# A change to a kernel

A Trainium2 kernel in Tile for eight cores. Each change is traced through the code before it is run; then its result is given, and at the end why.

## The inputs

From the reference program:

~~~python
D_MODEL = 1024
BATCH = 1
SEQ = 512
DEPTH = 1
ATTN_HEADS = 8
ATTN_HEAD_DIM = D_MODEL // 16
ATTN_WIDTH = ATTN_HEADS * ATTN_HEAD_DIM
RET_HEADS = 4
RET_HEAD_DIM = D_MODEL // 8
RET_WIDTH = RET_HEADS * RET_HEAD_DIM
MIX_WIDTH = ATTN_WIDTH + RET_WIDTH
N_IN_SLICES = 7
MOBA_BLOCK = 256
MOBA_TOPK = 3
Q_BLOCK = 128
RET_CHUNK = 256
REL_BUCKETS = 32
REL_MAX_DIST = 128
ROPE_BASE = 10000.0
N_GROUPS = 4
EXPERTS_PER_GROUP = 8
N_EXPERTS = N_GROUPS * EXPERTS_PER_GROUP
D_EXPERT = D_MODEL // 2
TOP_K_INNER = 2
ALPHA = (2.0 * DEPTH) ** 0.25
BETA = (8.0 * DEPTH) ** -0.25
LN_EPS = 1e-5
kernel_name = "hymba_moba_retnet_hmoe_deepnorm"
_drawn_inputs = setup_float32
def setup_float32(seed: int = 0) -> dict:
    key = jax.random.key(0)
    ks = jax.random.split(key, 16)
    f32 = jnp.float32
    x = jax.random.normal(ks[0], (BATCH, SEQ, D_MODEL), f32)
    w_in = jax.random.normal(ks[1], (DEPTH, D_MODEL, N_IN_SLICES * ATTN_WIDTH), f32) * D_MODEL ** -0.5
    col = jnp.arange(N_IN_SLICES * ATTN_WIDTH) // ATTN_WIDTH
    v_cols = (col == 2) | (col == 5)
    w_in = w_in * jnp.where(v_cols, BETA, 1.0).astype(f32)
    attn_out_gain = 1.0 + 0.02 * jax.random.normal(ks[2], (DEPTH, ATTN_WIDTH), f32)
    rel_bias_table = 0.5 * jax.random.normal(ks[3], (REL_BUCKETS, ATTN_HEADS), f32)
    w_out = jax.random.normal(ks[4], (DEPTH, MIX_WIDTH, D_MODEL), f32) * MIX_WIDTH ** -0.5 * BETA
    ln1_g = 1.0 + 0.02 * jax.random.normal(ks[5], (DEPTH, D_MODEL), f32)
    ln1_b = 0.02 * jax.random.normal(ks[6], (DEPTH, D_MODEL), f32)
    w_router_group = jax.random.normal(ks[7], (DEPTH, D_MODEL, N_GROUPS), f32) * D_MODEL ** -0.5
    b_router_group = 0.01 * jax.random.normal(ks[8], (DEPTH, N_GROUPS), f32)
    w_router_expert = jax.random.normal(ks[9], (DEPTH, D_MODEL, N_EXPERTS), f32) * D_MODEL ** -0.5
    b_router_expert = 0.01 * jax.random.normal(ks[10], (DEPTH, N_EXPERTS), f32)
    w_gate_up = jax.random.normal(ks[11], (DEPTH, N_EXPERTS, D_MODEL, 2 * D_EXPERT), f32) * D_MODEL ** -0.5 * BETA
    w_down = jax.random.normal(ks[12], (DEPTH, N_EXPERTS, D_EXPERT, D_MODEL), f32) * D_EXPERT ** -0.5 * BETA
    ln2_g = 1.0 + 0.02 * jax.random.normal(ks[13], (DEPTH, D_MODEL), f32)
    ln2_b = 0.02 * jax.random.normal(ks[14], (DEPTH, D_MODEL), f32)
    return {"x": x, "w_in": w_in, "attn_out_gain": attn_out_gain, "rel_bias_table": rel_bias_table,
            "w_out": w_out, "ln1_g": ln1_g, "ln1_b": ln1_b, "w_router_group": w_router_group,
            "b_router_group": b_router_group, "w_router_expert": w_router_expert,
            "b_router_expert": b_router_expert, "w_gate_up": w_gate_up, "w_down": w_down,
            "ln2_g": ln2_g, "ln2_b": ln2_b}
def setup_float32(seed=0):
    import zlib
    import numpy as np
    out = dict(_drawn_inputs(seed))
    spreads = {}
    factors = {'attn_out_gain': 23.628,
     'ln1_b': 2.678,
     'b_router_group': 63.271,
     'b_router_expert': 56.269,
     'ln2_g': 7.446,
     'ln2_b': 7.87}
    for name, (base, spread) in spreads.items():
        noise = np.random.default_rng([zlib.crc32(name.encode()), seed]).standard_normal(out[name].shape)
        drawn = base * np.exp(spread * noise) if base else spread * noise
        out[name] = __import__('jax').numpy.asarray(drawn.astype(out[name].dtype))
    for name, factor in factors.items():
        out[name] = (out[name] * factor).astype(out[name].dtype)
    return out
def setup_inputs():
    return {k: jnp.asarray(v).astype(jnp.bfloat16) for k, v in setup_float32(0).items()}
~~~

## The kernel

This version passes the check below. Lines that stand in the diff are not repeated here, as marked.

~~~python
import math
import numpy as np
import ml_dtypes
import concourse.bass as bass
from concourse import mybir
BF = mybir.dt.bfloat16
F32 = mybir.dt.float32
U32 = mybir.dt.uint32
I32 = mybir.dt.int32
ALU = mybir.AluOpType
ACT = mybir.ActivationFunctionType
AX = mybir.AxisListType
ET = mybir.EngineType
GROUPS = [list(range(8))]
ALPHA = 2.0 ** 0.25
# ... lines 16 to 26 stand in the diff
    c["ident"] = np.eye(128, dtype=np.float32).astype(bf)
    c["anti"] = np.eye(128, dtype=np.float32)[::-1].copy().astype(bf)
    half = 64
    inv = 10000.0 ** (-np.arange(half, dtype=np.float64) / half)
    ang = np.arange(512, dtype=np.float64)[None, :] * inv[:, None]
    cos = np.cos(ang)
    sin = np.sin(ang)
    rope = np.zeros((128, 2, 512), np.float64)
    rope[:64, 0] = cos
    rope[64:, 0] = cos
    rope[:64, 1] = sin
# ... lines 38 to 49 stand in the diff
    dist = 255 - np.arange(384)
    n = np.maximum(dist, 0)
    nf = np.maximum(n, 1).astype(np.float32)
    large = 16 + (np.log(nf / np.float32(16)) / np.float32(math.log(128 / 16)) * np.float32(16)).astype(np.int32)
    large = np.minimum(large, 31)
    bucket = np.where(n < 16, n, large)
    oh = np.zeros((32, 384), np.float32)
    oh[bucket, np.arange(384)] += 1.0
    oh[31] -= 1.0
    c["boh"] = oh.astype(bf)
    c["bmask"] = np.where(dist < 0, NEG, 0.0).astype(np.float32)[None, :]
    pair = np.zeros((128, 128), np.float32)
    for a in range(128):
        for b in range(128):
            if a % 64 == b % 64:
                pair[a, b] = 1.0
    c["pair"] = pair
    tri = np.zeros((128, 2, 128), np.float32)
    for a in range(128):
        for b in range(128):
            if a // 64 == b // 64:
                tri[a, 1, b] = 1.0
# ... lines 72 to 78 stand in the diff
    out = outs[0]
    V, S, T, G = nc.vector, nc.scalar, nc.tensor, nc.gpsimd
    cst = {k: nc.inline_tensor(v, name="c_" + k) for k, v in _consts().items()}
    pid = nc.partition_id()
    x = ins["x"][0]
    win = ins["w_in"][0].rearrange("(k p) (s c) -> p k s c", p=128, s=7)
    with tc.sbuf_pool(name="sb", bufs=1) as sb, tc.psum_pool(name="ps", bufs=8) as pp, \
            tc.sbuf_pool(name="wk", bufs=2) as wk:
        def bank(dt=F32):
            n = 512 if dt == F32 else 1024
            return pp.tile([128, n], dt, name="bank", tag="bank")
# ... lines 90 to 162 stand in the diff
        V.tensor_tensor(out=urow[:], in0=pv[0:1, 0:384], in1=bmask[:], op=ALU.add)
        udr = nc.dram_tensor("u_scratch", [1, 384], BF)
        G.dma_start(out=udr[:, :], in_=urow[:])
# ... lines 166 to 171 stand in the diff
            for k in range(8):
                T.transpose(pt[:, 128 * k:128 * k + 128], x4[:, i, 128 * k:128 * k + 128], ident[:])
            src = pt[:].rearrange("p (k t) -> p k t", k=8)
            if i % 2 == 0:
                V.tensor_copy(xT[:, :, 128 * i:128 * i + 128], src)
            else:
                S.copy(xT[:, :, 128 * i:128 * i + 128], src)
        pqk = bank()
        for k in range(8):
            T.matmul(pqk[:], lhsT=wqk[:, k].rearrange("p a b -> p (a b)"), rhs=xT[:, k], start=(k == 0), stop=(k == 7))
        qT = sb.tile([64, 512], BF, name="qT")
        kT = sb.tile([64, 512], BF, name="kT")
        S.mul(qT[:], pqk[0:64, :], 0.125)
        V.tensor_copy(kT[:], pqk[64:128, :])
        vv = sb.tile([128, 4, 128], BF, name="vv")
        snd = sb.tile([128, 4, 192], BF, name="snd")
        th = sb.tile([128, 4, 64], F32, name="th")
        for i in range(4):
            pvv = bank()
            for k in range(8):
                T.matmul(pvv[:, 0:192], lhsT=xT[:, k, 128 * i:128 * i + 128],
                         rhs=wv[:, k].rearrange("p a b -> p (a b)"), start=(k == 0), stop=(k == 7))
            V.tensor_copy(vv[:, i], pvv[:, 0:128])
            S.activation(th[:, i], pvv[:, 128:192], ACT.Tanh, scale=0.5)
            V.tensor_scalar(th[:, i], th[:, i], 0.5, 0.5, op0=ALU.mult, op1=ALU.add)
            V.tensor_tensor(out=snd[:, i, 128:192], in0=th[:, i], in1=pvv[:, 128:192], op=ALU.mult)
        rT = []
        for j in range(2):
# ... lines 200 to 209 stand in the diff
            V.tensor_tensor(out=b[64:128], in0=raw[0:64], in1=rope[0:64, 1], op=ALU.mult)
            V.tensor_tensor(out=r[:], in0=a[:], in1=b[:], op=ALU.add)
            rT.append(r)
        rqT, rkT = rT
        for i in range(4):
            n = 128 * (i + 1)
            ps = bank()
            T.matmul(ps[:, 0:n], lhsT=qT[:, 128 * i:128 * i + 128], rhs=kT[:, 0:n], start=True, stop=False)
            if i == 0:
                T.matmul(ps[:, 0:128], lhsT=anti[:], rhs=toe[:, 128:256], start=False, stop=True)
            else:
                T.matmul(ps[:, n - 256:n], lhsT=anti[:], rhs=toe[:], start=False, stop=True)
            nm = wk.tile([128, 1], F32, name="nm")
            V.tensor_reduce(out=nm[:], in_=ps[:, 0:n], axis=AX.X, op=ALU.max, negate=True)
            pe = wk.tile([128, 512], BF, name="pe")
            rs = wk.tile([128, 1], F32, name="rs")
            S.activation(pe[:, 0:n], ps[:, 0:n], ACT.Exp, bias=nm[:], scale=1.0, accum_out=rs[:])
            V.reciprocal(rs[:], rs[:])
            ptp = bank(BF)
            for j in range(i + 1):
                T.transpose(ptp[:, 128 * j:128 * j + 128], pe[:, 128 * j:128 * j + 128], ident[:])
            pts = wk.tile([128, 512], BF, name="pts")
            V.tensor_copy(pts[:, 0:n], ptp[:, 0:n])
            po = bank()
            for j in range(i + 1):
                T.matmul(po[:, 0:64], lhsT=pts[:, 128 * j:128 * j + 128], rhs=vv[:, j, 0:64], start=(j == 0), stop=(j == i))
            V.tensor_scalar(snd[:, i, 0:64], po[:, 0:64], rs[:], None, op0=ALU.mult)
        sT = []
        for j in range(4):
            n = 512 - 128 * j
            ps = bank()
            T.matmul(ps[:, 0:n], lhsT=rkT[:, 128 * j:128 * j + 128], rhs=rqT[:, 128 * j:512], start=True, stop=True)
            st = sb.tile([128, n], BF, name=f"sT{j}")
            V.scalar_tensor_tensor(out=st[:, 0:128], in0=ps[:, 0:128], scalar=dec[:, j:j + 1], in1=causal[:],
                                   op0=ALU.mult, op1=ALU.mult)
            if n > 128:
                S.activation(st[:, 128:n], ps[:, 128:n], ACT.Copy, scale=dec[:, j:j + 1])
            sT.append(st)
        for i in range(4):
            po = bank()
            for j in range(i + 1):
# ... lines 251 to 263 stand in the diff
        V.tensor_scalar(ssq[:], ssq[:], 1.0 / 512, EPS, op0=ALU.mult, op1=ALU.add)
        G.tensor_tensor(out=ssq[:], in0=ssq[:], in1=mhalf[0:64, 0:1], op=ALU.pow)
# ... lines 266 to 272 stand in the diff
            V.bn_aggr(mv[:, h], st6[:, h])
        rstd = sb.tile([64, 4], F32, name="rstd")
        V.tensor_scalar(rstd[:], mv[:, :, 1], EPS, None, op0=ALU.add)
        G.tensor_tensor(out=rstd[:], in0=rstd[:], in1=mhalf[0:64, :], op=ALU.pow)
        rn = sb.tile([64, 4, 128], F32, name="rn", tag="r_")
        for h in range(4):
            V.tensor_scalar(rn[:, h], retc[:, h], mv[:, h, 0:1], rstd[:, h:h + 1], op0=ALU.subtract, op1=ALU.mult)
        V.tensor_tensor(out=cat[:, 512:1024].rearrange("p (r f) -> p r f", r=8),
                        in0=rn[:].rearrange("p h (r f) -> p (h r) f", r=2), in1=rcv[:, :, 128:192], op=ALU.mult)
        pct = bank(BF)
        for k in range(8):
            T.transpose(pct[:, 64 * k:64 * k + 64], cat[:, 128 * k:128 * k + 128], ident[0:64, 0:64])
        catT = sb.tile([128, 8, 64], BF, name="catT")
        for k in range(4):
            V.tensor_tensor(out=catT[:, k], in0=pct[:, 64 * k:64 * k + 64],
                            in1=gain[:, k:k + 1].to_broadcast([128, 64]), op=ALU.mult)
        S.copy(catT[:, 4:8].rearrange("p k t -> p (k t)"), pct[:, 256:512])
        pm = bank()
        for k in range(8):
            for h in range(2):
                T.matmul(pm[64 * h:64 * h + 64, :], lhsT=catT[:, k], rhs=wo[:, k, 512 * h:512 * h + 512],
                         start=(k == 0), stop=(k == 7))
        def layer_norm(src, add, g, b, tag):
            r = sb.tile([128, 512], F32, name="r_" + tag, tag="r_")
            st = sb.tile([128, 2], F32, name="st_" + tag, tag="st_")
            V.scalar_tensor_tensor(out=r[:], in0=src[:], scalar=ALPHA, in1=add[:], op0=ALU.mult, op1=ALU.add,
                                   accum_out=st[:, 0:1])
            j2 = sb.tile([128, 512], F32, name="j_" + tag, tag="j_")
            S.activation(j2[:], r[:], ACT.Square, accum_out=st[:, 1:2])
            pst = bank()
            T.matmul(pst[:, 0:2], lhsT=pairm[:], rhs=st[:], start=True, stop=True)
            mm = sb.tile([128, 2], F32, name="mm_" + tag, tag="mm_")
            V.tensor_scalar(mm[:], pst[:, 0:2], 1.0 / 1024, None, op0=ALU.mult)
            var = sb.tile([128, 1], F32, name="var_" + tag, tag="var_")
            V.tensor_tensor(out=var[:], in0=mm[:, 0:1], in1=mm[:, 0:1], op=ALU.mult)
            V.scalar_tensor_tensor(out=var[:], in0=mm[:, 1:2], scalar=EPS, in1=var[:], op0=ALU.add, op1=ALU.subtract)
            G.tensor_tensor(out=var[:], in0=var[:], in1=mhalf[:, 0:1], op=ALU.pow)
            V.tensor_scalar(r[:], r[:], mm[:, 0:1], var[:], op0=ALU.subtract, op1=ALU.mult)
            V.tensor_tensor(out=r[:], in0=r[:], in1=g[:], op=ALU.mult)
            o = sb.tile([128, 512], BF, name="o_" + tag)
            V.tensor_tensor(out=o[:], in0=r[:], in1=b[:], op=ALU.add)
            return o
        hb = layer_norm(xown, pm, lnp["ln1_g"], lnp["ln1_b"], "ln1")
        pht = bank(BF)
        for c in range(4):
            T.transpose(pht[:, 128 * c:128 * c + 128], hb[:, 128 * c:128 * c + 128], ident[:])
        hT = sb.tile([128, 4, 128], BF, name="hT")
        V.tensor_copy(hT[:].rearrange("p c t -> p (c t)"), pht[:, 0:512])
        plg = bank()
        for o in range(2):
            for kk in range(8):
                h, c = kk // 4, kk % 4
                T.matmul(plg[64 * o:64 * o + 64, 0:36], lhsT=hT[:, c, 64 * h:64 * h + 64], rhs=wrt[:, kk],
                         start=(kk == 0), stop=(kk == 7))
        lg = sb.tile([128, 40], F32, name="lg")
# ... lines 328 to 335 stand in the diff
        V.max_index(gi8[:], g8[:], lg[:, 0:8])
        gif = sb.tile([128, 1], F32, name="gif")
        V.tensor_copy(gif[:], gi8[:, 0:1])
        ngm = sb.tile([128, 1], F32, name="ngm")
        V.tensor_scalar(ngm[:], g8[:, 0:1], -1.0, None, op0=ALU.mult)
        gex = sb.tile([128, 4], F32, name="gex")
        gsum = sb.tile([128, 1], F32, name="gsum")
        S.activation(gex[:], lg[:, 0:4], ACT.Exp, bias=ngm[:], scale=1.0, accum_out=gsum[:])
        pen = sb.tile([128, 4], F32, name="pen")
        V.tensor_scalar(pen[:], iota32[:, 0:4], gif[:], NEG, op0=ALU.not_equal, op1=ALU.mult)
        el = sb.tile([128, 4, 8], F32, name="el")
        V.tensor_tensor(out=el[:], in0=lg[:, 8:40].rearrange("p (g e) -> p g e", g=4),
                        in1=pen[:].unsqueeze(2).to_broadcast([128, 4, 8]), op=ALU.add)
        e8 = sb.tile([128, 8], F32, name="e8")
        ei8 = sb.tile([128, 8], U32, name="ei8")
        elf = el[:].rearrange("p g e -> p (g e)")
        V.max(e8[:], elf)
        V.max_index(ei8[:], e8[:], elf)
        eif = sb.tile([128, 2], F32, name="eif")
        V.tensor_copy(eif[:], ei8[:, 0:2])
        dd = sb.tile([128, 1], F32, name="dd")
        V.tensor_tensor(out=dd[:], in0=e8[:, 1:2], in1=e8[:, 0:1], op=ALU.subtract)
        ex = sb.tile([128, 1], F32, name="ex")
        S.activation(ex[:], dd[:], ACT.Exp)
        den = sb.tile([128, 1], F32, name="den")
        V.scalar_tensor_tensor(out=den[:], in0=ex[:], scalar=1.0, in1=gsum[:], op0=ALU.add, op1=ALU.mult)
        w1 = sb.tile([128, 1], F32, name="w1")
        V.reciprocal(w1[:], den[:])
        w2 = sb.tile([128, 1], F32, name="w2")
        V.tensor_tensor(out=w2[:], in0=w1[:], in1=ex[:], op=ALU.mult)
        W = sb.tile([128, 32], F32, name="W")
        W2 = sb.tile([128, 32], F32, name="W2")
        V.tensor_scalar(W[:], iota32[:], eif[:, 0:1], w1[:], op0=ALU.is_equal, op1=ALU.mult)
        V.tensor_scalar(W2[:], iota32[:], eif[:, 1:2], w2[:], op0=ALU.is_equal, op1=ALU.mult)
# ... lines 370 to 497 stand in the diff
~~~

## The check

Each version is built for the chip and then run in the instruction-level simulator with its race detector on. The run must end, and the outputs must be finite and agree with the reference within bounds. A version can fail by a data race, a semaphore race, a deadlock, NaN or inf, wrong values, a read of memory that it has not written, or a refusal by the build. The simulator fills memory that was never written with NaN and refuses most reads of bytes that still belong to an earlier tile. Tile gives a tile its slot at its first write; tiles of one tag take their slots in the order in which the code first writes them, while other ready work may be reordered; a deadlock over slots is found when the kernel is built.

## Change 1, to the kernel above

~~~diff
--- before.py
+++ after.py
@@ -16,11 +16,7 @@
 EPS = 1e-5
 NEG = -1.0e30
 def input_shard_spec():
-    eight = ("core_a", "core_b", "hbm")
-    return {
-        "w_gate_up": (None, eight, None, None),
-        "w_down": (None, eight, None, None),
-    }
+    return {}
 def _consts():
     bf = ml_dtypes.bfloat16
     c = {}
@@ -38,12 +34,13 @@
     rope[64:, 1] = -sin
     c["rope"] = rope.astype(np.float32).astype(bf)
     gam = 1.0 - np.exp(np.linspace(math.log(1.0 / 32), math.log(1.0 / 512), 4))
-    dec = np.zeros((8, 128, 8), np.float64)
+    dec = np.zeros((8, 128, 9), np.float64)
     t = np.arange(512).reshape(4, 128)
     for core in range(8):
         g = gam[core // 2]
         dec[core, :, 0:4] = (g ** (-(t - 256.0)) * (128.0 ** -0.5)).T
         dec[core, :, 4:8] = (g ** (t - 256.0)).T
+        dec[core, :, 8] = core
     c["decay"] = dec.astype(np.float32)
     kk = np.arange(128)
     c["causal"] = (kk[None, :] >= kk[:, None]).astype(np.float32).astype(bf)
@@ -72,7 +69,8 @@
                 if a < b:
                     tri[a, 0, b] = 1.0
     c["tri"] = tri.astype(bf)
-    c["iota"] = np.broadcast_to(np.arange(64, dtype=np.float32)[None, :], (128, 64)).copy()
+    c["iota"] = np.broadcast_to(np.arange(32, dtype=np.float32)[None, :], (128, 32)).copy()
+    c["iota1"] = np.broadcast_to(np.arange(1, 129, dtype=np.float32)[None, :], (128, 128)).astype(bf)
     return c
 def kernel(tc, ins, outs):
     nc = tc.nc
@@ -90,73 +88,27 @@
         def bcast(ap, n):
             return bass.AP(ap.tensor, ap.offset, [[0, n], [1, ap.shape[-1]]])
         ident = sb.tile([128, 128], BF, name="ident")
+        tabc = sb.tile([32, 1], BF, name="tabc")
+        def cload(name, shape, dt, eng=None):
+            t = sb.tile(shape, dt, name="k_" + name, tag="k_" + name)
+            (eng or S).dma_start(out=t[:], in_=cst[name][tuple(slice(None) for _ in shape)])
+            return t
+        x4 = sb.tile([128, 4, 1024], BF, name="x4", tag="bigA")
+        nc.sync.dma_start(out=tabc[:], in_=ins["rel_bias_table"][:, bass.ds(pid, 1)])
+        boh = cload("boh", [32, 384], BF)
+        bmask = cload("bmask", [1, 384], F32)
         S.dma_start(out=ident[:], in_=cst["ident"][:, :])
-        x4 = sb.tile([128, 4, 1024], BF, name="x4", tag="bigA")
         for i in range(4):
             S.dma_start(out=x4[:, i], in_=x[128 * i:128 * (i + 1), :])
-        wqk = sb.tile([128, 8, 2, 64], BF, name="wqk")
+        wqk = sb.tile([128, 8, 2, 64], BF, name="wqk", tag="wqk")
         wv = sb.tile([128, 8, 3, 64], BF, name="wv", tag="t4b")
         wr = sb.tile([128, 8, 2, 128], BF, name="wr", tag="t4a")
         for j, s in enumerate((0, 1)):
             nc.sync.dma_start(out=wqk[:, :, j], in_=win[:, :, s, bass.ds(pid * 64, 64)])
-        tabc = sb.tile([32, 1], BF, name="tabc")
-        nc.sync.dma_start(out=tabc[:], in_=ins["rel_bias_table"][:, bass.ds(pid, 1)])
         for j, s in enumerate((2, 5, 6)):
             nc.sync.dma_start(out=wv[:, :, j], in_=win[:, :, s, bass.ds(pid * 64, 64)])
         for j, s in enumerate((3, 4)):
             nc.sync.dma_start(out=wr[:, :, j], in_=win[:, :, s, bass.ds((pid // 2) * 128, 128)])
-        dec = sb.tile([128, 8], F32, name="dec")
-        nc.sync.dma_start(out=dec[:], in_=cst["decay"][bass.ds(pid, 1)].rearrange("o p f -> (o p) f"))
-        def cload(name, shape, dt):
-            t = sb.tile(shape, dt, name="k_" + name)
-            nc.sync.dma_start(out=t[:], in_=cst[name][tuple(slice(None) for _ in shape)])
-            return t
-        boh = cload("boh", [32, 384], BF)
-        bmask = cload("bmask", [1, 384], F32)
-        anti = cload("anti", [128, 128], BF)
-        rope = cload("rope", [128, 2, 512], BF)
-        causal = cload("causal", [128, 128], BF)
-        pairm = cload("pair", [128, 128], F32)
-        tri = cload("tri", [128, 2, 128], BF)
-        iota = cload("iota", [128, 64], F32)
-        wo = sb.tile([128, 8, 1024], BF, name="wo")
-        nc.sync.dma_start(out=wo[:], in_=ins["w_out"][0].rearrange("(k p) d -> p k d", p=128))
-        xo = x.rearrange("(i r a) (h f) -> r h a i f", i=4, r=8, h=2)
-        xown = sb.tile([128, 512], BF, name="xown")
-        for h in range(2):
-            nc.sync.dma_start(out=xown[64 * h:64 * h + 64],
-                              in_=xo[bass.ds(pid, 1), h].rearrange("r a i f -> (r a) i f"))
-        gain = sb.tile([128, 4], BF, name="gain")
-        nc.sync.dma_start(out=gain[:], in_=ins["attn_out_gain"][0].rearrange("(k p) -> p k", p=128))
-        lnp = {}
-        for nm in ("ln1_g", "ln1_b", "ln2_g", "ln2_b"):
-            t = sb.tile([128, 512], BF, name="p_" + nm)
-            for h in range(2):
-                nc.sync.dma_start(out=t[64 * h:64 * h + 64],
-                                  in_=bcast(ins[nm][0:1, 512 * h:512 * h + 512], 64))
-            lnp[nm] = t
-        wrt = sb.tile([128, 8, 36], BF, name="wrt")
-        nc.sync.dma_start(out=wrt[:, :, 0:4], in_=ins["w_router_group"][0].rearrange("(k p) e -> p k e", p=128))
-        nc.sync.dma_start(out=wrt[:, :, 4:36], in_=ins["w_router_expert"][0].rearrange("(k p) e -> p k e", p=128))
-        brt = sb.tile([128, 36], BF, name="brt")
-        nc.sync.dma_start(out=brt[:, 0:4], in_=bcast(ins["b_router_group"][0:1, :], 128))
-        nc.sync.dma_start(out=brt[:, 4:36], in_=bcast(ins["b_router_expert"][0:1, :], 128))
-        gu = [sb.tile([128, 8, 1024], BF, name=f"gu{e}") for e in range(4)]
-        dn = [sb.tile([128, 4, 1024], BF, name=f"dn{e}") for e in range(4)]
-        chain = []
-        def paced(o, i):
-            d = nc.sync.dma_start(out=o, in_=i)
-            if len(chain) >= 2:
-                tc.add_manual_dep(d.ins, chain[-2].ins.name,
-                                  mybir.DependencyInfo(mybir.DependencyClass.Sync, mybir.DependencyReason.DATA),
-                                  reason="pace")
-            chain.append(d)
-        for e in range(4):
-            wg = ins["w_gate_up"][0, e].rearrange("(k p) f -> p k f", p=128)
-            wd = ins["w_down"][0, e].rearrange("(k p) f -> p k f", p=128)
-            paced(gu[e][:, 0:4], wg[:, 0:4])
-            paced(gu[e][:, 4:8], wg[:, 4:8])
-            paced(dn[e][:], wd)
         pv = bank()
         T.matmul(pv[0:1, 0:384], lhsT=tabc[:], rhs=boh[:], start=True, stop=True)
         urow = sb.tile([1, 384], BF, name="urow")
@@ -166,6 +118,57 @@
         toe = sb.tile([128, 256], BF, name="toe")
         base = udr[:, :]
         G.dma_start(out=toe[:], in_=bass.AP(base.tensor, base.offset, [[1, 128], [1, 256]]))
+        anti = cload("anti", [128, 128], BF)
+        rope = cload("rope", [128, 2, 512], BF)
+        causal = cload("causal", [128, 128], BF)
+        dec = sb.tile([128, 9], F32, name="dec")
+        nc.sync.dma_start(out=dec[:], in_=cst["decay"][bass.ds(pid, 1)].rearrange("o p f -> (o p) f"))
+        chain = []
+        def paced(o, i, depth=3):
+            d = nc.sync.dma_start(out=o, in_=i)
+            if len(chain) >= depth:
+                tc.add_manual_dep(d.ins, chain[-depth].ins.name,
+                                  mybir.DependencyInfo(mybir.DependencyClass.Sync, mybir.DependencyReason.DATA),
+                                  reason="pace")
+            chain.append(d)
+        wo = sb.tile([128, 8, 1024], BF, name="wo", tag="big16")
+        wov = ins["w_out"][0].rearrange("(k p) d -> p k d", p=128)
+        for q in range(4):
+            paced(wo[:, 2 * q:2 * q + 2], wov[:, 2 * q:2 * q + 2])
+        xo = x.rearrange("(i r a) (h f) -> r h a i f", i=4, r=8, h=2)
+        xown = sb.tile([128, 512], BF, name="xown")
+        for h in range(2):
+            nc.sync.dma_start(out=xown[64 * h:64 * h + 64],
+                              in_=xo[bass.ds(pid, 1), h].rearrange("r a i f -> (r a) i f"))
+        gain = sb.tile([128, 4], BF, name="gain")
+        G.dma_start(out=gain[:], in_=ins["attn_out_gain"][0].rearrange("(k p) -> p k", p=128))
+        lnp = {}
+        for nm in ("ln1_g", "ln1_b", "ln2_g", "ln2_b"):
+            t = sb.tile([128, 512], BF, name="p_" + nm)
+            for h in range(2):
+                G.dma_start(out=t[64 * h:64 * h + 64], in_=bcast(ins[nm][0:1, 512 * h:512 * h + 512], 64))
+            lnp[nm] = t
+        wrt = sb.tile([128, 8, 36], BF, name="wrt")
+        G.dma_start(out=wrt[:, :, 0:4], in_=ins["w_router_group"][0].rearrange("(k p) e -> p k e", p=128))
+        G.dma_start(out=wrt[:, :, 4:36], in_=ins["w_router_expert"][0].rearrange("(k p) e -> p k e", p=128))
+        brt = sb.tile([128, 36], BF, name="brt")
+        G.dma_start(out=brt[:, 0:4], in_=bcast(ins["b_router_group"][0:1, :], 128))
+        G.dma_start(out=brt[:, 4:36], in_=bcast(ins["b_router_expert"][0:1, :], 128))
+        pairm = cload("pair", [128, 128], F32, nc.sync)
+        tri = cload("tri", [128, 2, 128], BF, nc.sync)
+        iota = cload("iota", [128, 32], F32, nc.sync)
+        iota1 = cload("iota1", [128, 128], BF, nc.sync)
+        gu = [sb.tile([128, 8, 1024], BF, name=f"gu{e}") for e in range(4)]
+        dn = [sb.tile([128, 4, 1024], BF, name=f"dn{e}") for e in range(4)]
+        def load_expert(g, d, idx):
+            wg = ins["w_gate_up"][0, bass.ds(idx, 1)].rearrange("o (k p) f -> p (o k) f", p=128)
+            wd = ins["w_down"][0, bass.ds(idx, 1)].rearrange("o (k p) f -> p (o k) f", p=128)
+            for q in range(4):
+                paced(g[:, 2 * q:2 * q + 2], wg[:, 2 * q:2 * q + 2])
+            for q in range(2):
+                paced(d[:, 2 * q:2 * q + 2], wd[:, 2 * q:2 * q + 2])
+        for e in range(4):
+            load_expert(gu[e], dn[e], pid * 4 + e)
         xT = sb.tile([128, 8, 512], BF, name="xT", tag="bigB")
         for i in range(4):
             pt = bank(BF)
@@ -200,10 +203,10 @@
             pr = bank()
             for k in range(8):
                 T.matmul(pr[:], lhsT=wr[:, k, j], rhs=xT[:, k], start=(k == 0), stop=(k == 7))
-            raw = sb.tile([128, 512], BF, name=f"raw{j}", tag="raw")
+            raw = wk.tile([128, 512], BF, name="pe")
             S.copy(raw[:], pr[:])
-            a = sb.tile([128, 512], BF, name=f"ra{j}", tag="ra")
-            b = sb.tile([128, 512], BF, name=f"rb{j}", tag="rb")
+            a = wk.tile([128, 512], BF, name="pts")
+            b = wk.tile([128, 512], BF, name="hid")
             r = sb.tile([128, 512], BF, name=f"rT{j}")
             V.tensor_tensor(out=a[:], in0=raw[:], in1=rope[:, 0], op=ALU.mult)
             V.tensor_tensor(out=b[0:64], in0=raw[64:128], in1=rope[64:128, 1], op=ALU.mult)
@@ -251,13 +254,13 @@
                 T.matmul(po[:, 0:64], lhsT=sT[j][:, 128 * (i - j):128 * (i - j) + 128], rhs=vv[:, j, 64:128],
                          start=(j == 0), stop=(j == i))
             V.tensor_scalar(snd[:, i, 64:128], po[:, 0:64], dec[:, 4 + i:5 + i], None, op0=ALU.mult)
-        rcv = sb.tile([64, 8, 192], BF, name="rcv")
+        rcv = sb.tile([64, 8, 192], BF, name="rcv", tag="t4b")
         with tc.collective(replica_groups=GROUPS, shared_outs=[rcv[:]], sems=1) as cc:
             inc = cc.remote_dma_broadcast_einops(rcv[:], snd[:], remote_sem=cc.sems[0], rearrange="R (S a) i f -> S (a i) R f")
             cc.wait_inc(cc.sems[0], inc, acquire=[rcv[:]])
         mhalf = sb.tile([128, 4], F32, name="mhalf")
         G.memset(mhalf[:], -0.5)
-        cat = sb.tile([64, 1024], BF, name="cat")
+        cat = sb.tile([64, 1024], BF, name="cat", tag="t4a")
         junk = sb.tile([64, 512], F32, name="junk", tag="j_")
         ssq = sb.tile([64, 1], F32, name="ssq")
         S.activation(junk[:].rearrange("p (r f) -> p r f", r=8), rcv[:, :, 0:64], ACT.Square, accum_out=ssq[:])
@@ -266,7 +269,7 @@
         V.tensor_scalar(cat[:, 0:512].rearrange("p (r f) -> p r f", r=8), rcv[:, :, 0:64], ssq[:], None, op0=ALU.mult)
         mv = sb.tile([64, 4, 2], F32, name="mv")
         st6 = sb.tile([64, 4, 6], F32, name="st6")
-        retc = sb.tile([64, 4, 128], BF, name="retc")
+        retc = sb.tile([64, 4, 128], BF, name="retc", tag="k_rope")
         V.tensor_copy(retc[:].rearrange("p h (r f) -> p (h r) f", r=2), rcv[:, :, 64:128])
         for h in range(4):
             V.bn_stats(st6[:, h], retc[:, h])
@@ -328,8 +331,7 @@
         V.memset(lg[:, 4:8], NEG)
         V.tensor_tensor(out=lg[:, 0:4], in0=plg[:, 0:4], in1=brt[:, 0:4], op=ALU.add)
         V.tensor_tensor(out=lg[:, 8:40], in0=plg[:, 4:36], in1=brt[:, 4:36], op=ALU.add)
-        iota32 = sb.tile([128, 32], F32, name="iota32")
-        V.tensor_copy(iota32[:], iota[:, 0:32])
+        iota32 = iota
         g8 = sb.tile([128, 8], F32, name="g8")
         gi8 = sb.tile([128, 8], U32, name="gi8")
         V.max(g8[:], lg[:, 0:8])
@@ -370,128 +372,207 @@
         V.tensor_tensor(out=W[:], in0=W[:], in1=W2[:], op=ALU.add)
         hall = sb.tile([128, 8, 512], BF, name="hall", tag="bigC")
         wall = sb.tile([128, 8, 4], F32, name="wall")
-        with tc.collective(replica_groups=GROUPS, shared_outs=[hall[:], wall[:]], sems=2) as cc:
+        wev = sb.tile([128, 8, 32], F32, name="wev")
+        with tc.collective(replica_groups=GROUPS, shared_outs=[hall[:], wall[:], wev[:]], sems=3) as cc:
+            i1 = cc.remote_dma_broadcast_einops(wall[:], W[:], remote_sem=cc.sems[1], rearrange="R p (S e) -> S p R e")
+            i2 = cc.remote_dma_broadcast_einops(wev[:], W[:], remote_sem=cc.sems[2], repeat="R p f -> S p R f")
             i0 = cc.remote_dma_broadcast_einops(hall[:], hb[:], remote_sem=cc.sems[0], repeat="R p f -> S p R f")
-            i1 = cc.remote_dma_broadcast_einops(wall[:], W[:], remote_sem=cc.sems[1], rearrange="R p (S e) -> S p R e")
+            cc.wait_inc(cc.sems[1], i1, acquire=[wall[:]])
+            cc.wait_inc(cc.sems[2], i2, acquire=[wev[:]])
             cc.wait_inc(cc.sems[0], i0, acquire=[hall[:]])
-            cc.wait_inc(cc.sems[1], i1, acquire=[wall[:]])
-        M = sb.tile([128, 8, 4], BF, name="M")
-        V.tensor_scalar(M[:], wall[:], 0.0, None, op0=ALU.is_gt)
-        wbf = sb.tile([128, 8, 4], BF, name="wbf")
-        V.tensor_copy(wbf[:], wall[:])
-        Mf = M[:].rearrange("p r e -> p (r e)")
-        ppos = bank()
-        T.matmul(ppos[:, 0:32], lhsT=tri[:, 0], rhs=Mf, start=True, stop=False)
-        for r in range(7):
-            T.matmul(ppos[:, 4 * (r + 1):32].rearrange("p (a e) -> p a e", e=4), lhsT=tri[:, 1],
-                     rhs=M[:, r:r + 1].to_broadcast([128, 7 - r, 4]), start=False, stop=(r == 6))
-        ptot = bank()
-        for r in range(8):
-            T.matmul(ptot[:, 0:4], lhsT=tri[:, 1], rhs=M[:, r], start=(r == 0), stop=(r == 7))
-        posm = sb.tile([128, 8, 4], F32, name="posm")
-        V.tensor_scalar(posm[:], M[:], -1024.0, 1024.0, op0=ALU.mult, op1=ALU.add)
-        V.tensor_tensor(out=posm[:], in0=posm[:], in1=ppos[:, 0:32].rearrange("p (r e) -> p r e", e=4), op=ALU.add)
-        nch = sb.tile([128, 4], F32, name="nch")
-        cnt_i = sb.tile([128, 4], I32, name="cnt_i")
-        V.tensor_scalar(nch[:], ptot[:, 0:4], -1.0, 0.0, op0=ALU.add, op1=ALU.max)
-        V.tensor_copy(cnt_i[:], nch[:])
-        zs = sb.tile([128, 8, 512], BF, name="zs", tag="bigA")
-        def gather_gu(e, pos_e, hid):
-            oh = wk.tile([128, 8, 64], BF, name="oh")
-            V.tensor_tensor(out=oh[:], in0=iota[:].unsqueeze(1).to_broadcast([128, 8, 64]),
-                            in1=pos_e.unsqueeze(2).to_broadcast([128, 8, 64]), op=ALU.is_equal)
+        def positions(w, ne, tag):
+            M = sb.tile([128, 8, ne], BF, name="M" + tag)
+            V.tensor_scalar(M[:], w[:], 0.0, None, op0=ALU.is_gt)
+            ppos = bank()
+            T.matmul(ppos[:, 0:8 * ne], lhsT=tri[:, 0], rhs=M[:].rearrange("p r e -> p (r e)"), start=True, stop=False)
+            for r in range(7):
+                T.matmul(ppos[:, ne * (r + 1):8 * ne].rearrange("p (a e) -> p a e", e=ne), lhsT=tri[:, 1],
+                         rhs=M[:, r:r + 1].to_broadcast([128, 7 - r, ne]), start=False, stop=(r == 6))
+            pos = sb.tile([128, 8, ne], F32, name="pos" + tag)
+            V.scalar_tensor_tensor(out=pos[:], in0=ppos[:, 0:8 * ne].rearrange("p (r e) -> p r e", e=ne), scalar=1.0,
+                                   in1=M[:], op0=ALU.add, op1=ALU.mult)
+            return M, pos
+        _, pos4 = positions(wall, 4, "b")
+        posb = sb.tile([128, 8, 4], BF, name="posbf")
+        V.tensor_scalar(posb[:], pos4[:], 200.0, None, op0=ALU.min)
+        wbf = sb.tile([64, 8, 4], BF, name="wbf")
+        V.tensor_copy(wbf[:], wall[0:64])
+        def onehot(pos, w, ne, tag):
+            n = 128 // ne
+            oh = wk.tile([128, 8, ne, n], BF, name="oh")
+            V.tensor_tensor(out=oh[:], in0=iota1[:, 0:n].unsqueeze(1).unsqueeze(1).to_broadcast([128, 8, ne, n]),
+                            in1=pos.unsqueeze(3).to_broadcast([128, 8, ne, n]), op=ALU.is_equal)
+            ohw = wk.tile([64, 8, 128], BF, name="ohw")
+            G.tensor_tensor(out=ohw[:].rearrange("p r (e n) -> p r e n", e=ne), in0=oh[0:64],
+                            in1=w.unsqueeze(3).to_broadcast([64, 8, ne, n]), op=ALU.mult)
+            return oh, ohw
+        def gather(oh):
             pxa, pxb = bank(), bank()
             for c in range(4):
                 for r in range(8):
                     for h, px in ((0, pxa), (1, pxb)):
-                        T.matmul(px[:, 64 * c:64 * c + 64], lhsT=hall[64 * h:64 * h + 64, r, 128 * c:128 * c + 128],
-                                 rhs=oh[64 * h:64 * h + 64, r], start=(r == 0), stop=(r == 7))
-            xt = wk.tile([128, 8, 64], BF, name="xt")
-            S.copy(xt[:, 0:4].rearrange("p k t -> p (k t)"), pxa[:, 0:256])
-            V.tensor_copy(xt[:, 4:8].rearrange("p k t -> p (k t)"), pxb[:, 0:256])
-            pg = bank()
+                        T.matmul(px[:, 128 * c:128 * c + 128], lhsT=hall[64 * h:64 * h + 64, r, 128 * c:128 * c + 128],
+                                 rhs=oh[64 * h:64 * h + 64, r].rearrange("p e n -> p (e n)"),
+                                 start=(r == 0), stop=(r == 7))
+            xt = wk.tile([128, 8, 128], BF, name="xt")
+            S.copy(xt[:, 0:4].rearrange("p k t -> p (k t)"), pxa[:])
+            V.tensor_copy(xt[:, 4:8].rearrange("p k t -> p (k t)"), pxb[:])
+            return xt
+        def scatmat(ohw, sc):
+            psc = bank(BF)
+            for r in range(8):
+                T.transpose(psc[:, 64 * r:64 * r + 64], ohw[:, r], ident[0:64, 0:64])
+            V.tensor_copy(sc, psc[:, 0:512])
+        def gate_up(xt, gs):
+            n = 128 // len(gs)
+            pg, pu = bank(), bank()
             for f in range(8):
-                for k in range(8):
-                    T.matmul(pg[:, 64 * f:64 * f + 64], lhsT=gu[e][:, k, 128 * f:128 * f + 128], rhs=xt[:, k],
-                             start=(k == 0), stop=(k == 7))
-            tg = wk.tile([128, 256], F32, name="tg")
-            S.activation(tg[:], pg[:, 0:256], ACT.Tanh, scale=0.5)
-            t2 = wk.tile([128, 256], F32, name="t2")
-            V.scalar_tensor_tensor(out=t2[:], in0=tg[:], scalar=1.0, in1=pg[:, 0:256], op0=ALU.add, op1=ALU.mult)
-            V.scalar_tensor_tensor(out=hid[:].rearrange("p f t -> p (f t)"), in0=t2[:], scalar=0.5, in1=pg[:, 256:512],
+                p = pg if f < 4 else pu
+                for q, g in enumerate(gs):
+                    o = 128 * (f % 4) + n * q
+                    for k in range(8):
+                        T.matmul(p[:, o:o + n], lhsT=g[:, k, 128 * f:128 * f + 128], rhs=xt[:, k, n * q:n * q + n],
+                                 start=(k == 0), stop=(k == 7))
+            tg = wk.tile([128, 512], F32, name="tg")
+            S.activation(tg[:], pg[:], ACT.Tanh, scale=0.5)
+            t2 = tg
+            V.scalar_tensor_tensor(out=t2[:], in0=tg[:], scalar=1.0, in1=pg[:], op0=ALU.add, op1=ALU.mult)
+            hid = wk.tile([128, 512], BF, name="hid")[:].rearrange("p (f t) -> p f t", f=4)
+            V.scalar_tensor_tensor(out=hid.rearrange("p f t -> p (f t)"), in0=t2[:], scalar=0.5, in1=pu[:],
                                    op0=ALU.mult, op1=ALU.mult)
-            return oh
-        def down(e, hid, oh, y, sc):
-            py = bank()
+            return hid
+        def down(hid, ds_, y):
+            n = 128 // len(ds_)
+            py = [bank(), bank()]
             for f in range(4):
                 for h in range(2):
-                    T.matmul(py[64 * h:64 * h + 64, :], lhsT=hid[:, f], rhs=dn[e][:, f, 512 * h:512 * h + 512],
-                             start=(f == 0), stop=(f == 3))
-            pw = bank()
-            for h in range(2):
-                for r in range(8):
-                    T.matmul(pw[64 * h:64 * h + 64, 0:1], lhsT=oh[0:64, r], rhs=wbf[0:64, r, e:e + 1],
-                             start=(r == 0), stop=(r == 7))
-            ws = wk.tile([128, 1], F32, name="ws")
-            V.tensor_copy(ws[:], pw[:, 0:1])
-            S.activation(y, py[:], ACT.Copy, scale=ws[:])
-            psc = bank(BF)
-            for h in range(2):
-                for r in range(8):
-                    T.transpose(psc[64 * h:64 * h + 64, 64 * r:64 * r + 64], oh[0:64, r], ident[0:64, 0:64])
-            V.tensor_copy(sc, psc[:, 0:512])
-        yall = sb.tile([128, 4, 512], BF, name="yall", tag="t4a")
-        scall = sb.tile([128, 4, 512], BF, name="scall", tag="t4b")
-        ys, scs = [], []
-        for e in range(4):
-            hid = wk.tile([128, 4, 64], BF, name="hid")
-            oh = gather_gu(e, posm[:, :, e], hid)
-            y, sc = yall[:, e], scall[:, e]
-            down(e, hid, oh, y, sc)
-            ys.append(y)
-            scs.append(sc)
-        def scatter(ylist, slist, accumulate):
+                    for q, d in enumerate(ds_):
+                        T.matmul(py[h][n * q:n * q + n, :], lhsT=hid[:, f, n * q:n * q + n],
+                                 rhs=d[:, f, 512 * h:512 * h + 512], start=(f == 0), stop=(f == 3))
+            S.copy(y[:, 0:512], py[0][:])
+            V.tensor_copy(y[:, 512:1024], py[1][:])
+        zsa = sb.tile([128, 2, 8, 256], BF, name="zsa", tag="bigA")
+        zs = [zsa[:, q] for q in range(2)]
+        def scatter(units, q, accumulate):
             for r in range(8):
-                pz = [bank(), bank()]
-                for h in range(2):
-                    for q in range(len(ylist)):
-                        T.matmul(pz[h][64 * h:64 * h + 64, :], lhsT=slist[q][64 * h:64 * h + 64, 64 * r:64 * r + 64],
-                                 rhs=ylist[q][64 * h:64 * h + 64, :], start=(q == 0), stop=(q == len(ylist) - 1))
-                for h in range(2):
-                    o = zs[64 * h:64 * h + 64, r]
-                    i = pz[h][64 * h:64 * h + 64, :]
-                    if accumulate:
-                        V.tensor_tensor(out=o, in0=i, in1=o, op=ALU.add)
-                    elif h == 0:
-                        V.tensor_copy(o, i)
-                    else:
-                        S.copy(o, i)
-        scatter(ys, scs, False)
-        for e in range(4):
-            cnt = nc.values_load(cnt_i[0:1, e:e + 1], min_val=0, max_val=512)
-            pos_x = sb.tile([128, 8], F32, name=f"posx{e}")
-            V.tensor_copy(pos_x[:], posm[:, :, e])
-            with tc.For_i(0, cnt // 64, 1) as it:
-                V.tensor_scalar(pos_x[:], pos_x[:], -64.0, None, op0=ALU.add)
-                hid = wk.tile([128, 4, 64], BF, name="hidx")
-                oh = gather_gu(e, pos_x[:], hid)
-                y = wk.tile([128, 512], BF, name="yx")
-                sc = wk.tile([128, 512], BF, name="scx")
-                down(e, hid, oh, y[:], sc[:])
-                scatter([y], [sc], True)
-        zr = sb.tile([128, 8, 512], BF, name="zr", tag="bigB")
-        with tc.collective(replica_groups=GROUPS, shared_outs=[zr[:]], sems=1) as cc:
-            inc = cc.remote_dma_broadcast_einops(zr[:], zs[:], remote_sem=cc.sems[0], rearrange="R p S f -> S p R f")
-            cc.wait_inc(cc.sems[0], inc, acquire=[zr[:]])
+                pz = bank()
+                for u, (y, sc) in enumerate(units):
+                    for h in range(2):
+                        T.matmul(pz[64 * h:64 * h + 64, 0:256], lhsT=sc[:, 64 * r:64 * r + 64],
+                                 rhs=y[:, 512 * h + 256 * q:512 * h + 256 * q + 256],
+                                 start=(u == 0), stop=(u == len(units) - 1))
+                if accumulate:
+                    V.tensor_tensor(out=zs[q][:, r], in0=pz[:, 0:256], in1=zs[q][:, r], op=ALU.add)
+                elif r % 2 == 0:
+                    V.tensor_copy(zs[q][:, r], pz[:, 0:256])
+                else:
+                    S.copy(zs[q][:, r], pz[:, 0:256])
+        y01 = sb.tile([128, 2, 1024], BF, name="y01", tag="t4a")
+        ys = [y01[:, 0], y01[:, 1], sb.tile([128, 1024], BF, name="y2", tag="wqk")[:]]
+        sc3 = sb.tile([128, 3, 512], BF, name="sc3", tag="t4b")
+        scs = [sc3[:, u] for u in range(3)]
+        Mx, posx = positions(wev, 32, "x")
+        ptot = bank()
+        for r in range(8):
+            T.matmul(ptot[:, 0:32], lhsT=tri[:, 1], rhs=Mx[:, r], start=(r == 0), stop=(r == 7))
+        xc = sb.tile([128, 32], F32, name="xc")
+        V.tensor_scalar(xc[:], ptot[:, 0:32], 64.0, None, op0=ALU.is_gt)
+        for lim in (192.0, 320.0, 448.0):
+            V.scalar_tensor_tensor(out=xc[:], in0=ptot[:, 0:32], scalar=lim, in1=xc[:], op0=ALU.is_gt, op1=ALU.add)
+        ones = sb.tile([128, 32], F32, name="ones")
+        G.memset(ones[:], 1.0)
+        incl = sb.tile([128, 32], F32, name="incl")
+        V.tensor_tensor_scan(incl[:], ones[:], xc[:], 0.0, ALU.mult, ALU.add)
+        toti = sb.tile([128, 1], I32, name="toti")
+        V.tensor_copy(toti[:], incl[:, 31:32])
+        def item(jcol, rd):
+            def t(n, dt=F32):
+                return sb.tile([128, n], dt, name=f"it{rd}_{n}_{len(made)}")
+            made = []
+            def mk(n, dt=F32):
+                v = t(n, dt)
+                made.append(v)
+                return v
+            cmp = mk(32)
+            ej = mk(1)
+            V.tensor_scalar(cmp[:], incl[:], jcol, 0.0, op0=ALU.is_le, op1=ALU.add, accum_out=ej[:])
+            cm2 = mk(32)
+            exj = mk(1)
+            V.scalar_tensor_tensor(out=cm2[:], in0=incl[:], scalar=jcol, in1=xc[:], op0=ALU.is_le, op1=ALU.mult,
+                                   accum_out=exj[:])
+            eji = mk(1, I32)
+            V.tensor_scalar(eji[:], ej[:], 31.0, None, op0=ALU.min)
+            off = mk(1)
+            V.tensor_tensor(out=off[:], in0=jcol, in1=exj[:], op=ALU.subtract)
+            V.tensor_scalar(off[:], off[:], 128.0, 64.0, op0=ALU.mult, op1=ALU.add)
+            sel = mk(32)
+            V.tensor_scalar(sel[:], iota[:], ej[:], None, op0=ALU.is_equal)
+            selb = sel[:].unsqueeze(1).to_broadcast([128, 8, 32])
+            tmp = sb.tile([128, 8, 32], F32, name=f"tmp{rd}", tag="tmp")
+            V.tensor_tensor(out=tmp[:], in0=posx[:], in1=selb, op=ALU.mult)
+            ps = mk(8)
+            V.tensor_reduce(out=ps[:], in_=tmp[:], axis=AX.X, op=ALU.add)
+            pb = sb.tile([128, 8, 1], BF, name=f"pb{rd}")
+            V.tensor_scalar(pb[:].rearrange("p r o -> p (r o)"), ps[:], off[:], 200.0, op0=ALU.subtract, op1=ALU.min)
+            tmw = tmp[0:64]
+            V.tensor_tensor(out=tmw, in0=wev[0:64], in1=sel[0:64].unsqueeze(1).to_broadcast([64, 8, 32]), op=ALU.mult)
+            wx = sb.tile([64, 8], F32, name=f"wx{rd}")
+            V.tensor_reduce(out=wx[:], in_=tmw, axis=AX.X, op=ALU.add)
+            wxb = sb.tile([64, 8, 1], BF, name=f"wxb{rd}")
+            V.tensor_copy(wxb[:].rearrange("p r o -> p (r o)"), wx[:])
+            return eji, pb, wxb
+        gx = sb.tile([128, 8, 1024], BF, name="gx", tag="big16")
+        dx = sb.tile([128, 4, 1024], BF, name="dx", tag="bigB")
+        eji, pbx, wxb = item(dec[:, 8:9], 0)
+        ev = nc.values_load(eji[0:1, 0:1], engines=[ET.SP], min_val=0, max_val=31)
+        load_expert(gx, dx, ev)
+        ohs = [onehot(posb[:, :, 0:2], wbf[:, :, 0:2], 2, "a"), onehot(posb[:, :, 2:4], wbf[:, :, 2:4], 2, "b")]
+        xts = [gather(ohs[0][0]), gather(ohs[1][0])]
+        hids = [gate_up(xts[0], gu[0:2])]
+        scatmat(ohs[0][1], scs[0])
+        scatmat(ohs[1][1], scs[1])
+        ohx, ohwx = onehot(pbx[:], wxb[:], 1, "x")
+        xtx = gather(ohx)
+        down(hids[0], dn[0:2], ys[0])
+        hids.append(gate_up(xts[1], gu[2:4]))
+        scatmat(ohwx, scs[2])
+        down(hids[1], dn[2:4], ys[1])
+        hidx = gate_up(xtx, [gx])
+        down(hidx, [dx], ys[2])
+        units = [(ys[u], scs[u]) for u in range(3)]
+        for q in range(2):
+            scatter(units, q, False)
+        tot = nc.values_load(toti[0:1, 0:1], min_val=0, max_val=16)
+        with tc.If(tot > 8):
+            j2 = sb.tile([128, 1], F32, name="j2")
+            V.tensor_scalar(j2[:], dec[:, 8:9], 8.0, None, op0=ALU.add)
+            eji2, pb2, wxb2 = item(j2[:], 1)
+            ev2 = nc.values_load(eji2[0:1, 0:1], engines=[ET.SP], min_val=0, max_val=31)
+            chain.clear()
+            load_expert(gx, dx, ev2)
+            oh2, ohw2 = onehot(pb2[:], wxb2[:], 1, "y")
+            xt2 = gather(oh2)
+            scatmat(ohw2, scs[2])
+            hid2 = gate_up(xt2, [gx])
+            down(hid2, [dx], ys[2])
+            for q in range(2):
+                scatter([(ys[2], scs[2])], q, True)
+        zra = sb.tile([128, 2, 8, 256], BF, name="zra", tag="bigB")
+        zr = [zra[:, q] for q in range(2)]
         pf = bank()
-        for r in range(8):
-            T.matmul(pf[:], lhsT=ident[:], rhs=zr[:, r], start=(r == 0), stop=(r == 7))
+        with tc.collective(replica_groups=GROUPS, shared_outs=[zra[:]], sems=2) as cc:
+            for q in range(2):
+                inc = cc.remote_dma_broadcast_einops(zr[q], zs[q], remote_sem=cc.sems[q], rearrange="R p S f -> S p R f")
+                cc.wait_inc(cc.sems[q], inc, acquire=[zr[q]])
+        for q in range(2):
+            for r in range(8):
+                T.matmul(pf[:, 256 * q:256 * q + 256], lhsT=ident[:], rhs=zr[q][:, r], start=(r == 0), stop=(r == 7))
         ob = layer_norm(hb, pf, lnp["ln2_g"], lnp["ln2_b"], "ln2")
         fin = sb.tile([128, 8, 512], BF, name="fin", tag="bigC")
         with tc.collective(replica_groups=GROUPS, shared_outs=[fin[:]], sems=1) as cc:
             inc = cc.remote_dma_broadcast_einops(fin[:], ob[:], remote_sem=cc.sems[0], repeat="R p f -> S p R f")
             cc.wait_inc(cc.sems[0], inc, acquire=[fin[:]])
-        ov = out[0].rearrange("(i r a) (h f) -> h r a i f", i=4, r=8, h=2)
+        ov = out[0].rearrange("(i r a) (h f) -> h a i r f", i=4, r=8, h=2)
         for h in range(2):
-            for r in range(8):
-                (nc.sync if r % 2 else nc.scalar).dma_start(out=ov[h, r], in_=fin[64 * h:64 * h + 64, r])
+            (nc.sync if h else nc.scalar).dma_start(
+                out=ov[h], in_=fin[64 * h:64 * h + 64])
~~~

### Trace

1. Hunks in order.
 - `input_shard_spec` becomes empty, so `w_gate_up` and `w_down` hold all 32 experts.
 - `decay` gains column 8, the core number. `iota` shrinks to 32; `iota1` (1..128, bf16) is new.
 - Loads are reordered over SP, ACT and Pool. `paced` has depth 3. `wo` gets tag `big16`, `wqk` its own tag.
 - `raw`, `a`, `b` move to `wk` under `pe`, `pts`, `hid`.
 - `rcv` takes `t4b`, `cat` takes `t4a`, `retc` takes `k_rope`. `iota32` aliases `iota`.
 - The dispatch collective gains `wev` and a third semaphore. Expert code is rewritten: two pairs of local experts, one extra item per core, and a second item under `tc.If(tot > 8)`.
 - The return collective goes in two halves, and the output goes in two DMAs.

2. Weights. `load_expert(gu[e], dn[e], pid * 4 + e)` slices `[0, ds(idx,1)]` to [1,1024,1024] and rearranges to `p (o k) f`, [128,8,1024]. Here o has size 1 and its step equals 8 k-steps, so it merges. Four pieces of two k fill `gu`, and two pieces fill `dn`. The extra expert's `ev` is bounded to 0..31 and loaded on SP, the engine that issues the DMA.

3. Can `paced` form a cycle? Each entry waits on the one three earlier: `wo` 0..3, experts 4..27, `gx`/`dx` 28..33. All edges point backwards. `gx` also needs `wo`'s release (the `pm` matmuls), and `dx` needs `xT`'s. Neither depends on a later load. Within the If, `chain.clear()` removes edges to outside instructions.

4. Tags, in first-write order with sizes per partition.
 - `bigA`: x4 8192, zsa 8192. `bigB`: xT, dx, zra, 8192 each. `big16`: wo, gx, 16384 each.
 - `t4b`: wv 3072, rcv 3072, sc3 3072. `t4a`: wr 4096, cat 2048, y01 4096.
 - `wqk`: 2048, then y2 2048. `k_rope`: 2048, then retc 1024.

 Each earlier tile's last read precedes the next tile's first write in the code. `zra` follows the If that rewrites `dx`. Of the tiles listed here, the two that peers write, `rcv` and `zra`, are listed in `shared_outs`, as `zr` was in the same `bigB` slot. Total space is about 180 KiB: experts 96, big16 16, the three bigs 24, `wk` about 22, the rest small. The Trainium skill's SBUF page gives roughly 208 KiB usable, so space is comfortable.

5. `wk` with two slots. `oh`: a, b, x; the third needs a's readers, which are `gather(ohs[0][0])` and Pool's multiply, both earlier in code. `ohw`: the third needs `scatmat(ohs[0][1])`, earlier. `xt`: `xtx` needs `gate_up(xts[0])`, earlier. `hid`: `hidx` needs `down(hids[0])`, earlier. No third writer precedes the readers it needs.

6. Positions. For `ne=32`, `ppos[:, 0:256]` is started by one matmul over all 256 columns. At r=0, columns 32..255 get seven copies of `M[:, 0]`; at r=6, columns 224..255 get one. This adds the counts of earlier cores. `(ppos+1)*M` gives ranks from 1, and 0 for unchosen tokens. `posb` caps at 200, an integer exact in bf16, against `iota1` 1..64. So the local pass takes ranks 1..64.

7. Extra items. `xc` counts thresholds 64, 192, 320, 448, which is the number of further chunks of 128. The scan with `ones` gives inclusive sums. With 1024 assignments, the most items come from 15 experts of at least 65, so at most 15. Items 0..7 go to cores in round one, 8..15 in round two under `tot > 8`. That covers all.

8. `item`: `ej` counts `incl <= j`, the owner's index. `off = (j - exj)*128 + 64`, and `ps - off` lies in 1..128 for the chunk's tokens. Rank 0 and ranks up to 64 give values at or below 0 and match nothing. If j is past the end, `ej` is 32, `sel` is all zero, the index is clipped to 31, and the weights are zero. `exj` comes from `scalar_tensor_tensor` with `op1=ALU.mult` and `accum_out`. Is that output a sum or a product? The layer norm's use has `op1=ALU.add` and cannot distinguish the two. The Trainium skill does not say. A product would break every core whose item is a second chunk or a later expert's. This stays a risk.

9. PSUM groups. `gather` writes `pxa` only from row tile 0 and `pxb` only from row tile 64. The Trainium skill's PSUM page says different row tiles may not share a bank; they do not here. The column groups within a bank run one after another over c, so a start's bit clearing meets only finished sums. `gate_up` also completes each (f, q) group before the next. `down` interleaves q=0 and q=1 over f in one bank, but at partitions 0..63 and 64..127, hence different quadrants, and the clearing is per bank and quadrant. `scatter` does likewise over h. `pf` finishes columns 0..255 before starting 256..511.

10. Shapes through the expert path. `xt` is [128,8,128], each chunk copied from 512 columns of one bank. `hid[:, f, 64:128]` as lhsT writes `py[h][64:128]`. `scatmat` transposes [64,128] into [128,64] eight times, 512 columns of bf16 out of 1024. `scatter` then contracts 128 slots, so `sc[:, 64r..]` and `y` agree. The result lands at h*64 + token, as the return collective expects. First writes of `zs` are `accumulate=False` for all r, and the If only adds.

11. Operand rules. Pool's `ohw` multiply has both inputs in SBUF. `ptot`, `ppos` and `pz` are the single PSUM inputs of their VectorE instructions. The tanh buffer `t2 = tg` is rewritten in place by a same-shape op. `iota` is now exactly 32 wide, which suits `iota32[:, 0:4]` and the full uses.

12. Collectives. Three sends carry three separate semaphores. In the return, half 0 is awaited before half 1 is sent; half 0 needs only peers' half 0, which no core withholds, and each half has its own semaphore.

13. Output. `ov[h]` is [16,4,8,512] against `fin` [64,8,512]; partition 4a+i matches the order `a i`. In DRAM the i step, 131072, is 8 times r's 16384, so i and r merge into 32. The earlier form already paired [16,4,512] with [64,512]. Whether the builder accepts these two sides is not shown. All 64 × 8 rows are named once.

14. Weighing. No race, cycle or unwritten read came out of the traced lines. The riskiest new access is the peers' write into `rcv` and `zra` in reused slots, closed by `shared_outs=[rcv[:]]` and `shared_outs=[zra[:]]`. Two points remain open, the accumulate with `op1` mult and the output DMA; neither shows a fault. The forecast is a pass.

Verdict before the run: it passes the check (chance of passing: 75 in 100).

### Result

The version passed the check.

## Why change 1 passed

A near version deadlocked:

~~~text
concourse.bass_interp.DeadlockException: Deadlock detected!
Tile posb_647 (needed by I-648, InstTensorScalarPtr from kernel.py::397) is waiting for a slot of tag 'posb' (without tag= or offset=, a tile's tag is its name) of pool 'sb' (bufs=1); all of that tag's slots are held by posb_645.
Tile zra_1787 (needed by I-1789, InstRemoteDMABroadcastHostgenTriggerAnt from kernel.py::563) is waiting for a slot of tag 'bigB' of pool 'sb' (bufs=1); all of that tag's slots are held by dx_689.
If the tiles on a line above must be live at the same time, raise bufs= for their tag or give some of them another tag.
[cut]
~~~

From that version to this one:

~~~diff
--- before.py
+++ after.py
@@ -394,5 +394,5 @@
             return M, pos
         _, pos4 = positions(wall, 4, "b")
-        posb = sb.tile([128, 8, 4], BF, name="posb")
+        posb = sb.tile([128, 8, 4], BF, name="posbf")
         V.tensor_scalar(posb[:], pos4[:], 200.0, None, op0=ALU.min)
         wbf = sb.tile([64, 8, 4], BF, name="wbf")
@@ -576,3 +576,3 @@
         for h in range(2):
             (nc.sync if h else nc.scalar).dma_start(
-                out=ov[h], in_=fin[64 * h:64 * h + 64].rearrange("(a i) r f -> a i r f", i=4))
+                out=ov[h], in_=fin[64 * h:64 * h + 64])
~~~

The easiest place to break is a tile name composed inside the helper. `positions(wall, 4, "b")` creates `pos = sb.tile([128, 8, ne], F32, name="pos" + tag)`, so its name is `posb`. By the message's rule, a tile without `tag=` or `offset=` takes its name as its tag, and pool `sb` has `bufs=1`.

The near version gave the next tile the same name, `name="posb"`. Its writer is `V.tensor_scalar(posb[:], pos4[:], 200.0, None, op0=ALU.min)`, which reads `pos4`, the tile holding the only slot. That slot comes free only after this read, and the read's instruction needs the slot to write. The message says so: `posb_647`, needed by `I-648`, waits while `posb_645` holds every slot of the tag.

The message's second line, `zra_1787` waiting for `dx_689` on `bigB`, is likely a consequence: `dx`'s readers come after the stuck expert work.

`name="posbf"` gives the bf16 copy a tag of its own, so both tiles can live at once. The other call makes `Mx` and `posx`, names no other printed tile uses. The build of the near version gave no program, so nothing of it reached a chip. The present version passed in the simulator; a chip run is not run.

The trace in hindsight. The forecast was right, but no step compared the tile names, so the collision was never closed: step 4 lists only reused tags, and step 6 checks `posb` for values alone. Step 4's "about 180 KiB" is false: the printed `sb` tiles outside the large tags come to about 47 KiB, so 96 + 16 + 24 + 22 + 47 is about 205 KiB, close to the 208 KiB that the step calls comfortable. Step 12's "half 0 is awaited before half 1 is sent" is false: by default `cc.wait_inc` executes nothing; it orders later uses of its `acquire=` buffer, here `zr[0]`, and half 1's send uses `zs[1]` and `zr[1]`. The pass settles step 13's doubt: the builder accepts that output DMA. Step 8's accumulate doubt is settled only for the loads the test produced. Its claim that a product would break every second chunk is false: for a further chunk of the first overfull expert, the sum in `exj` is 0 and the product is 0 too, so only items of later overfull experts would break. Step 14 ranked `rcv` and `zra` as riskiest.

To carry over. When a change adds a helper that composes tile names from an argument in a `bufs=1` pool, expand each name and compare it with every explicit one. With one slot, a tile whose first writer reads another tile of the same tag cannot get its slot.
